# A change to a kernel

A Trainium2 kernel in Tile. Each change is traced through the code before it is run; then its result is given, and at the end why.

## The inputs

From the reference program:

~~~python
D_MODEL = 1024
BATCH = 1
SEQ = 1024
DEPTH = 1
DEC_BATCH = 8
DEC_SEQ = 4
PAST_LEN = 8192
PAGE_SIZE = 128
POOL_WINDOWS = (2, 4, 8, 16)
POOL_GROUPS = len(POOL_WINDOWS)
POOL_WIDTH = D_MODEL
POOL_GROUP_DIM = POOL_WIDTH // POOL_GROUPS
POOL_HIST = max(POOL_WINDOWS) - 1
MLSTM_WIDTH = 2 * D_MODEL
N_HEADS = 4
HEAD_DIM = MLSTM_WIDTH // N_HEADS
CONV_W = 4
PLE_DIM = 256
CHUNK = 128
EPS = 1e-6
F_BIAS_LO = 3.0
F_BIAS_HI = 6.0
SPLIT_SIZES = (POOL_WIDTH, POOL_WIDTH, 2 * MLSTM_WIDTH, MLSTM_WIDTH, MLSTM_WIDTH, MLSTM_WIDTH, 2 * N_HEADS, 2 * D_MODEL)
N_IN = sum(SPLIT_SIZES)
SPLIT_OFFSETS = tuple(int(v) for v in np.cumsum(SPLIT_SIZES)[:-1])
kernel_name = 'hybrid_pool_mlstm_decode_step'
_drawn_inputs = setup_inputs
def setup_inputs(seed: int = 0) -> dict:
    key = jax.random.key(seed)
    ks = jax.random.split(key, 32)
    def nrm(k, shape, s):
        return jax.random.normal(k, shape, jnp.float32) * s
    f_bias = jnp.linspace(F_BIAS_LO, F_BIAS_HI, N_HEADS, dtype=jnp.float32)[None, :] + nrm(ks[21], (DEPTH, N_HEADS), 0.1)
    i_bias = nrm(ks[22], (DEPTH, N_HEADS), 0.1)
    return {
        'x_prompt': nrm(ks[0], (BATCH, SEQ, D_MODEL), 1.0),
        'x_sample': nrm(ks[1], (DEC_BATCH, DEC_SEQ, D_MODEL), 1.0),
        'state_pool': nrm(ks[2], (DEPTH, DEC_BATCH, POOL_HIST, POOL_WIDTH), 1.0),
        'state_conv': nrm(ks[3], (DEPTH, DEC_BATCH, CONV_W - 1, 2 * MLSTM_WIDTH), 1.0),
        'state_mlstm_C': nrm(ks[4], (DEPTH, DEC_BATCH, N_HEADS, HEAD_DIM, HEAD_DIM), HEAD_DIM ** -0.5),
        'state_mlstm_n': nrm(ks[5], (DEPTH, DEC_BATCH, N_HEADS, HEAD_DIM), 0.1),
        'state_mlstm_m': nrm(ks[6], (DEPTH, DEC_BATCH, N_HEADS), 1.0),
        'p_prompt': nrm(ks[7], (DEPTH, BATCH, SEQ, PLE_DIM), 1.0),
        'p_sample': nrm(ks[8], (DEPTH, DEC_BATCH, DEC_SEQ, PLE_DIM), 1.0),
        'norm_w': 1.0 + nrm(ks[9], (DEPTH, D_MODEL), 0.05),
        'w_in': nrm(ks[10], (DEPTH, D_MODEL, N_IN), D_MODEL ** -0.5),
        'b_if': jnp.concatenate([i_bias, f_bias], axis=-1),
        'conv_w': nrm(ks[11], (DEPTH, CONV_W, 2 * MLSTM_WIDTH), CONV_W ** -0.5),
        'conv_b': nrm(ks[12], (DEPTH, 2 * MLSTM_WIDTH), 0.01),
        'pool_w': nrm(ks[13], (DEPTH, POOL_GROUPS, POOL_GROUP_DIM, POOL_GROUP_DIM), POOL_GROUP_DIM ** -0.5),
        'pool_scale': 1.0 + nrm(ks[14], (DEPTH, POOL_WIDTH), 0.05),
        'w_pool_down': nrm(ks[15], (DEPTH, POOL_WIDTH, D_MODEL), POOL_WIDTH ** -0.5),
        'mlstm_norm_w': 1.0 + nrm(ks[16], (DEPTH, MLSTM_WIDTH), 0.05),
        'w_mlstm_down': nrm(ks[17], (DEPTH, MLSTM_WIDTH, D_MODEL), MLSTM_WIDTH ** -0.5),
        'w_out': nrm(ks[18], (DEPTH, D_MODEL, D_MODEL), D_MODEL ** -0.5),
        'w_ple': nrm(ks[19], (DEPTH, PLE_DIM, D_MODEL), PLE_DIM ** -0.5),
        'ple_norm_w': 1.0 + nrm(ks[20], (DEPTH, D_MODEL), 0.05),
        'w_ple_gate': nrm(ks[23], (DEPTH, D_MODEL, D_MODEL), D_MODEL ** -0.5),
        'final_norm_w': 1.0 + nrm(ks[24], (D_MODEL,), 0.05),
    }
def setup_inputs(seed=0):
    import zlib
    import numpy as np
    out = dict(_drawn_inputs(seed))
    spreads = {}
    factors = {'conv_b': 2.695, 'pool_scale': 4.746, 'mlstm_norm_w': 4.308, 'ple_norm_w': 27.224}
    for name, (base, spread) in spreads.items():
        noise = np.random.default_rng([zlib.crc32(name.encode()), seed]).standard_normal(out[name].shape)
        drawn = base * np.exp(spread * noise) if base else spread * noise
        out[name] = __import__('jax').numpy.asarray(drawn.astype(out[name].dtype))
    for name, factor in factors.items():
        out[name] = (out[name] * factor).astype(out[name].dtype)
    return out
~~~

## The kernel

This version passes the check below. Parts that the changes do not touch are left out, as marked.

~~~python
from contextlib import ExitStack
import numpy as np
import concourse.bacc as bacc
import concourse.bass as bass
import concourse.tile as tile
from concourse import bass_utils, mybir
from concourse.masks import make_identity
F32 = mybir.dt.float32
F32R = mybir.dt.float32r
AF = mybir.ActivationFunctionType
ALU = mybir.AluOpType
AX = mybir.AxisListType
PSUM = bass.MemoryType.PSUM
DRAM = bass.MemoryType.DRAM
P = 128
D = 1024
T = 1024
DB, DS = 8, 4
NS = DB * DS
NT = T + NS
H, DH = 4, 512
M = H * DH
KT = D // P
L = 128
NCH = T // L
CW = NT // 3
EPS = 1e-6
NEG = -1e30
BIG = -3e38
PH = 15
PLE = 256
KSC = float(DH) ** -0.5
O_PIN, O_PZ, O_Q, O_K = 0, D, 2 * D, 2 * D + M
O_V = 2 * D + 2 * M
O_O = O_V + M
O_Z = O_O + M
O_IF = O_Z + M
O_GA = O_IF + 2 * H
O_GB = O_GA + D
RATE_A, RATE_S = 16.0, 1.85
HT = T // 2
SH = NS // 2
HH = HT + SH
CH = HH // 2
class Block:
    def __init__(self, tr, c0):
        self.tr, self.c0 = tr, c0
        self.w = [None] * 7
        self.saved = {}
        self.raw = [[], []]
        self.begin()
    def begin(self):
        pass
    def sample(self):
        pass
    def run(self, i):
        tr = self.tr
        if i == 0:
            self.chain = tr.mm2()
            self.product(self.chain, 0, True, False)
            self.save("a")
        elif i == 1:
            x = tr.mm2()
            self.product(x, 1, True, True)
            self.take(0, 0, x, "a")
        elif i == 2:
            self.d = tr.mm2()
            self.product(self.d, 2, True, False)
        elif i == 3:
            self.product(self.chain, 3, False, False)
            self.save("b")
        elif i == 4:
            self.product(self.chain, 4, False, False)
            self.save("c")
            late = self.bring(1, 1, self.d, "c")
            self.late = late
        elif i == 5:
            self.product(self.chain, 5, False, True)
            self.take(1, 0, self.chain, None)
            self.give(1, 1, self.late)
        else:
            self.product(self.d, 6, False, True)
            self.take(0, 1, self.d, "b")
            self.done()
    def take(self, fh, th, ps, other):
        self.give(fh, th, self.bring(fh, th, ps, other))
    def done(self):
        pass
OPS = ("B11", "B21", "M1", "M2", "T3", "N4", "B22")
class FeatBlock(Block):
    def load(self, f):
        if f == 0:
            self.r = self.tr.raw_w(self.tr.I["w_in"], self.c0, 0)
            self.history()
    def history(self):
        pass
    def prep(self, i):
        tr, (r1, r2) = self.tr, self.r
        tt = tr.nc.vector.tensor_tensor
        f1, f2 = slice(0, P), slice(P, 2 * P)
        if i == 0:
            self.w[0] = tr.split_w(r1[:, :, f1])
        elif i == 1:
            hi, lo = tr.split_w(r2)
            self.w[1], self.w[5] = [(hi[:, :, f], lo[:, :, f]) for f in (f1, f2)]
        elif i == 2:
            x = tr.t(tr.wp, [P, 4, 256], "wraw", bufs=tr.nraw)
            tt(out=x[:, :, f1], in0=r1[:, :, f2], in1=r2[:, :, f2], op=ALU.add)
            tt(out=x[:, :, f2], in0=r1[:, :, f1], in1=x[:, :, f1], op=ALU.subtract)
            hi, lo = tr.split_w(x)
            self.w[2], self.w[3] = [(hi[:, :, f], lo[:, :, f]) for f in (f1, f2)]
            tt(out=r1[:, :, f2], in0=r1[:, :, f1], in1=r1[:, :, f2], op=ALU.subtract)
            tt(out=r1[:, :, f1], in0=r2[:, :, f1], in1=x[:, :, f2], op=ALU.add)
        elif i == 4:
            hi, lo = tr.split_w(r1)
            self.w[6], self.w[4] = [(hi[:, :, f], lo[:, :, f]) for f in (f1, f2)]
    def product(self, ps, i, start, stop):
        (wh, wl), (ah, al) = self.w[i], self.tr.ops[OPS[i]]
        for j in range(2):
            c = slice(j * CH, (j + 1) * CH)
            for k in range(4):
                for n, (st, mv) in enumerate(((wh, ah), (wh, al), (wl, ah))):
                    self.tr.nc.tensor.matmul(ps[:, j, :CH], lhsT=st[:, k], rhs=mv[k][:, c],
                                             start=start and k == 0 and n == 0, stop=stop and k == 3 and n == 2,
                                             skip_group_check=True)
    def save(self, name):
        tr = self.tr
        self.saved[name] = tr.t(tr.gp, [P, HH], "s", bufs=tr.nsb).rearrange("p (a n) -> p a n", a=2)
        tr.nc.scalar.activation(self.saved[name], self.chain[:, :, :CH], AF.Copy)
    def out(self, dst, ps, other, func=AF.Copy):
        nc = self.tr.nc
        d = dst.rearrange("p (a n) -> p a n", a=2)
        if other is None:
            nc.scalar.activation(d, ps[:, :, :CH], func)
        else:
            nc.vector.tensor_tensor(out=d, in0=ps[:, :, :CH], in1=self.saved[other], op=ALU.add)
            if func != AF.Copy:
                nc.scalar.activation(dst, dst, func)
class TokBlock(Block):
    def __init__(self, tr, h, kind):
        self.h, self.kind = h, kind
        super().__init__(tr, {"v": O_V, "o": O_O, "z": O_Z}[kind] + h * DH)
    def begin(self):
        tr = self.tr
        self.func = {"v": AF.Copy, "o": AF.Sigmoid, "z": AF.Silu}[self.kind]
        self.dst = {"v": tr.vD, "o": tr.oD, "z": tr.zD}[self.kind][self.h]
    def load(self, f):
        for a, r in zip(self.raw, self.tr.raw_w(self.tr.I["w_in"], self.c0, f)):
            a.append(r)
    def prep(self, i):
        tr, r = self.tr, self.raw
        tt = tr.nc.vector.tensor_tensor
        if i == 2:
            self.x = tr.t(tr.wp, [P, 4, 256], "wraw", bufs=tr.nraw)
            tt(out=self.x, in0=r[0][1], in1=r[1][1], op=ALU.add)
        elif i == 3:
            tt(out=self.x, in0=r[0][0], in1=self.x, op=ALU.subtract)
        elif i == 4:
            tt(out=r[0][1], in0=r[0][0], in1=r[0][1], op=ALU.subtract)
        elif i == 6:
            tt(out=self.x, in0=r[1][0], in1=self.x, op=ALU.add)
        self.w[i] = tr.split_w((r[0][0], r[1][0], self.x, self.x, r[0][1], r[1][1], self.x)[i] if i > 1 else r[i][0])
    def product(self, ps, i, start, stop):
        (wh, wl), (ah, al) = self.w[i], self.tr.ops[OPS[i]]
        for t in range(4):
            c = slice(t * P, (t + 1) * P)
            for k in range(4):
                for n, (st, mv) in enumerate(((ah, wh), (ah, wl), (al, wh))):
                    self.tr.nc.tensor.matmul(ps[:, t // 2, t % 2 * 256:t % 2 * 256 + 256], lhsT=st[k][:, c],
                                             rhs=mv[:, k], start=start and t % 2 == 0 and k == 0 and n == 0,
                                             stop=stop and k == 3 and n == 2, skip_group_check=True)
    def save(self, name):
        tr = self.tr
        self.saved[name] = [tr.t(tr.gp, [P, HH], "s", bufs=tr.nsb)[:, :512] for _ in range(2)]
        for j, x in enumerate(self.saved[name]):
            tr.nc.scalar.activation(x, self.chain[:, j], AF.Copy)
    def sample(self):
        tr, nc = self.tr, self.tr.nc
        ps = tr.few_part(self.raw)
        part = tr.t(tr.gp, [P, 512], "part", bufs=2)
        nc.scalar.activation(part[0:64], ps[64:128], AF.Copy)
        nc.vector.tensor_tensor(out=part[0:64], in0=ps[0:64], in1=part[0:64], op=ALU.add)
        res = tr.t(tr.gp, [P, 512], "part", bufs=2)[:NS]
        nc.scalar.activation(res, part[32:64], AF.Copy)
        nc.vector.tensor_tensor(out=res, in0=part[0:32], in1=res, op=ALU.add)
        if self.kind != "v":
            nc.scalar.activation(res, res, self.func)
        nc.sync.dma_start({"v": tr.vSD, "o": tr.oSD, "z": tr.zSD}[self.kind][self.h], res)
    def bring(self, fh, th, ps, other):
        tr, nc = self.tr, self.tr.nc
        out = []
        for j in range(2):
            st = tr.t(tr.gp, [P, 3 + HH + 28], "z", bufs=tr.nz)[:, :512]
            if other is None:
                nc.scalar.activation(st, ps[:, j], self.func)
            else:
                nc.vector.tensor_tensor(out=st, in0=ps[:, j], in1=self.saved[other][j], op=ALU.add)
                if self.kind != "v":
                    nc.scalar.activation(st, st, self.func)
            out.append(st)
        return out
    def give(self, fh, th, out):
        for j, st in enumerate(out):
            r0 = th * HT + j * 2 * P
            self.tr.nc.sync.dma_start(
                self.dst[r0:r0 + 2 * P, fh * 256:(fh + 1) * 256].rearrange("(a p) n -> p a n", p=P),
                st.rearrange("p (a n) -> p a n", a=2))
class ConvBlock(FeatBlock):
    def __init__(self, tr, h, kind, g):
        self.h, self.isq, self.g = h, kind == "q", g
        super().__init__(tr, (O_Q if self.isq else O_K) + h * DH + g * 256)
    def begin(self):
        self.f0 = (0 if self.isq else 16) + self.h * 4 + self.g * 2
        self.cols = slice(self.f0 * P, (self.f0 + 2) * P)
        self.last = {}
    def history(self):
        tr, nc, g = self.tr, self.tr.nc, self.tr.gp
        self.new = tr.t(g, [P, 2, 27], "new", bufs=2)
        self.hist = tr.t(g, [P, 2, 24], "hist", bufs=2)
        h1 = tr.t(g, [P, 512], "part", bufs=2)[:24, :256]
        nc.sync.dma_start(h1, tr.I["state_conv"][:, :, self.cols].rearrange("b j f -> (b j) f"))
        ps = tr.miscps()
        for f in range(2):
            nc.tensor.transpose(ps[:, f * 24:(f + 1) * 24], h1[:, f * P:(f + 1) * P], tr.ident[:24, :24])
        nc.scalar.activation(self.hist, ps[:, :48].rearrange("p (f r) -> p f r", f=2), AF.Copy)
    def bring(self, fh, th, ps, other):
        z = self.tr.t(self.tr.gp, [P, 3 + HH + 28], "z", bufs=self.tr.nz)
        self.out(z[:, 3:3 + HH], ps, other)
        return z
    def give(self, f, th, z):
        tr, nc, g = self.tr, self.tr.nc, self.tr.gp
        ft = self.f0 + f
        wc = lambda i: tr.cw[:, i, ft:ft + 1]
        b4 = lambda x, n: x.rearrange("p (b t) -> p b t", t=n)
        zs, samp = b4(z[:, 3 + HH:], 7), b4(z[:, 3 + HT:3 + HH], DS)
        if th == 0:
            nc.gpsimd.memset(z[:, 0:3], 0.0)
            self.last[f] = tr.t(g, [P, 3], "zc", bufs=6)
            nc.gpsimd.tensor_copy(self.last[f], z[:, HT:HT + 3])
        else:
            nc.gpsimd.tensor_copy(z[:, 0:3], self.last[f])
            nc.gpsimd.tensor_copy(self.new[:, f, 0:3], z[:, HT:HT + 3])
        nc.scalar.activation(zs[:, :, 0:3], b4(self.hist[:, f, 12 * th:12 * th + 12], 3), AF.Copy)
        nc.scalar.activation(zs[:, :, 3:7], samp, AF.Copy)
        nc.gpsimd.tensor_copy(b4(self.new[:, f, 3 + 12 * th:15 + 12 * th], 3), samp[:, :, 1:4])
        tot = HH + 28
        acc = tr.t(g, [P, 3 + HH + 28], "z", bufs=tr.nz)[:, 3:]
        nc.scalar.activation(acc, z[:, 3:], AF.Identity, scale=wc(3), bias=tr.cb[:, ft:ft + 1])
        for o in range(3):
            nc.vector.scalar_tensor_tensor(out=acc, in0=z[:, o:o + tot], scalar=wc(o), in1=acc, op0=ALU.mult,
                                           op1=ALU.add)
        dst = (tr.qs if self.isq else tr.ks)[:, ft % 16, th * SH:(th + 1) * SH]
        nc.scalar.activation(b4(dst, DS), b4(acc[:, HH:], 7)[:, :, 3:7], AF.Silu)
        nc.scalar.activation(acc[:, :HT], acc[:, :HT], AF.Silu)
        nc.sync.dma_start(tr.qkD[self.h][:, (0 if self.isq else 4) + ft % 4, th * HT:(th + 1) * HT], acc[:, :HT])
    def done(self):
        tr, nc, O = self.tr, self.tr.nc, self.tr.O
        ps = tr.miscps()
        for f in range(2):
            nc.tensor.transpose(ps[:27, f * P:(f + 1) * P], self.new[:, f, :], tr.ident)
        st = tr.t(tr.gp, [P, 512], "part", bufs=2)[:27, :256]
        nc.scalar.activation(st, ps[:27, :256], AF.Copy)
        nc.sync.dma_start(O["new_conv_prompt"][:, self.cols], st[0:3, :])
        nc.sync.dma_start(O["new_conv_sample"][:, :, self.cols].rearrange("b t f -> (b t) f"), st[3:27, :])
class Trunk:
    def __init__(self, ctx, nc, tc, I, O):
        self.ctx, self.nc, self.tc, self.I, self.O = ctx, nc, tc, I, O
        self.n = 0
        self.bg = None
    def pool(self, name, side="left"):
        st = ExitStack()
        kw = dict(reuse_waits="tile")
        p = st.enter_context(self.tc.tile_pool(name=name, bufs=1, side=side, **kw))
        return p, st
    def t(self, pool, shape, tag, dt=F32, bufs=1):
        self.n += 1
        return pool.tile(list(shape), dt, name=f"{tag}_{self.n}", tag=tag, bufs=bufs)
    def mmps(self):
        return self.t(self.ps, [P, 512], "mm", bufs=self.nmm)
    def mm2(self):
        return self.t(self.ps, [P, 2, 512], "mm2", bufs=3)
    def miscps(self):
        return self.t(self.ps, [P, 512], "misc", bufs=self.nmisc)
    def hi(self, out, in_, scale=None):
        if scale is None:
            self.nc.scalar.activation(out, in_, AF.Copy)
        else:
            self.nc.scalar.activation(out, in_, AF.Identity, scale=scale)
    def lo(self, out, in_, hi, scale=None):
        if scale is None:
            self.nc.vector.tensor_tensor(out=out, in0=in_, in1=hi.bitcast(F32), op=ALU.subtract)
        else:
            self.nc.vector.scalar_tensor_tensor(out=out, in0=in_, scalar=scale, in1=hi.bitcast(F32),
                                                op0=ALU.mult, op1=ALU.subtract)
    def mm3(self, ps, sh, sl, mh, ml, start, stop):
        mm = self.nc.tensor.matmul
        mm(ps, lhsT=sh, rhs=mh, start=start, stop=False)
        mm(ps, lhsT=sh, rhs=ml, start=False, stop=False)
        mm(ps, lhsT=sl, rhs=mh, start=False, stop=stop)
    def rstd(self, pool, ss, n, rows=P):
        nc = self.nc
        ms = self.t(pool, [P, 1], "rs_ms", bufs=3)
        nc.vector.tensor_scalar(out=ms[:rows], in0=ss, scalar1=1.0 / n, scalar2=EPS, op0=ALU.mult, op1=ALU.add)
        r = self.t(pool, [P, 1], "rs_r", bufs=3)
        nc.gpsimd.tensor_tensor(out=r[:rows], in0=ms[:rows], in1=self.mhalf[:rows], op=ALU.pow)
        return r[:rows]
    def load_w(self, ap, n, scale=None):
# ... lines 308 to 310 left out
        for k0 in range(0, kt, 4):
            kk = min(4, kt - k0)
            raw = self.t(self.wp, [P, 4, 256], "wraw", bufs=self.nraw)
            nc.sync.dma_start(raw[:, :kk, :n], ap[k0 * P:(k0 + kk) * P].rearrange("(k p) n -> p k n", p=P))
            hi = self.t(self.wp, [P, 4, 256], "whi", F32R, bufs=3)
# ... lines 316 to 327 left out
    def few(self, ps, rows, w):
        kt = len(w)
        for k in range(kt):
            g = slice(32 * (k % 4), 32 * (k % 4) + 32)
            self.nc.tensor.matmul(ps[g, :], lhsT=rows[:, k, :], rhs=w[k][2], start=k < 4, stop=k >= kt - 4)
    def sum4(self, out, ps, pool, groups=4):
        nc = self.nc
        n = out.shape[-1]
        tmp = self.t(pool, [NS, 3, 256], "part")
        for g in range(1, groups):
            nc.scalar.activation(tmp[:, g - 1, :n], ps[32 * g:32 * g + 32, :], AF.Copy)
        nc.vector.tensor_tensor(out=out, in0=ps[0:NS, :], in1=tmp[:, 0, :n], op=ALU.add)
        for g in range(2, groups):
            nc.vector.tensor_tensor(out=out, in0=out, in1=tmp[:, g - 1, :n], op=ALU.add)
# ... lines 342 to 354 left out
    def feed(self, gen, rate):
        self.bg, self.rate, self.acc = gen, rate, 0.0
    def tick(self):
        if self.bg is None:
            return
        self.acc += self.rate
        while self.acc >= 1.0 and self.bg is not None:
            self.acc -= 1.0
            if next(self.bg, None) is None:
                self.bg = None
    def drain(self):
        while self.bg is not None:
            if next(self.bg, None) is None:
                self.bg = None
    def consts(self):
        nc, I = self.nc, self.I
        c = self.cp
        self.ident = self.t(c, [P, P], "ident")
# ... lines 373 to 383 left out
        nc, I = self.nc, self.I
# ... lines 385 to 394 left out
        ps = self.miscps()
# ... lines 396 to 421 left out
    def norm_in(self, first):
        nc, I = self.nc, self.I
# ... lines 424 to 431 left out
        tiles = [xa[i // 2][:, i % 2, :] for i in range(4)]
        for i in range(4):
            nc.sync.dma_start(tiles[i], I["x_prompt"][i * P:(i + 1) * P, :])
        nc.sync.dma_start(xs[:NS], I["x_sample"])
        v0 = self.t(g, [P, 512], "part", bufs=2)[:8, :P]
        nc.sync.dma_start(v0, I["norm_w"].rearrange("(a b) -> a b", b=P))
        def norm(i, x, rows):
            ss = self.t(g, [P, 1], "xss", bufs=3)
            if i % 3 == 1:
                nc.vector.scalar_tensor_tensor(out=junk[:rows, i % 2], in0=x[:rows], scalar=1.0, in1=x[:rows],
                                               op0=ALU.mult, op1=ALU.mult, accum_out=ss[:rows])
            else:
                nc.scalar.activation(junk[:rows, i % 2], x[:rows], AF.Square, accum_out=ss[:rows])
            r = self.rstd(g, ss[:rows], D, rows)
            nc.vector.tensor_scalar(out=x[:rows], in0=x[:rows], scalar1=r, scalar2=None, op0=ALU.mult)
        def turned(xs, ps, k):
            for a, x in enumerate(xs):
                nc.tensor.transpose(ps[:, a * P:(a + 1) * P], x[:, k * P:(k + 1) * P], self.ident)
            return ps
        def both(hi, lo, src, scale=None):
            self.hi(hi, src, scale)
            self.lo(lo, src, hi, scale)
# ... lines 454 to 456 left out
        ps = self.miscps()
        nc.tensor.transpose(ps[:, :8], v0, self.ident[:8, :8])
        nc.vector.tensor_copy(self.nw, ps[:, :8])
        early, late = slice(0, HT), slice(HH, HH + HT)
        r1, r2 = [], []
        for k in range(KT):
            if k % 2 == 0:
                two = self.mm2()
            ps = turned(tiles, two[:, k % 2], k)
            nw = self.nw[:, k:k + 1]
# ... lines 467 to 470 left out
            else:
                nc.vector.tensor_scalar(out=r, in0=ps, scalar1=nw, scalar2=None, op0=ALU.mult)
            (r1 if k < 4 else r2).append(r)
        ps = self.miscps()
        for k in range(KT):
            nc.tensor.transpose(ps[:, k * NS:(k + 1) * NS], xs[:NS, k * P:(k + 1) * P], self.ident[:NS, :NS])
        v = ps[:, :KT * NS].rearrange("p (k t) -> p k t", t=NS)
        hs = self.hs
# ... lines 479 to 481 left out
        first()
        xb = [self.t(self.wp, [P, D], "wraw", bufs=self.nraw) for i in range(4)]
        for i in range(4):
            nc.sync.dma_start(xb[i], I["x_prompt"][(4 + i) * P:(5 + i) * P, :])
# ... lines 486 to 489 left out
        n4 = [[], []]
        tt = lambda: self.t(g, [P, HH], "s", bufs=self.nsb)[:, :HT]
        samp = slice(HH + HT, NT)
        s11, s21, s12, s22 = hs[:, :4, :SH], hs[:, 4:, :SH], hs[:, :4, SH:], hs[:, 4:, SH:]
        both(self.hh[:, 4:, samp], self.hl[:, 4:, samp], s22)
        sums = self.t(g, [P, HH], "s", bufs=self.nsb)[:, :4 * 4 * SH].rearrange("p (i k t) -> p i k t", i=4, k=4)
        vtt = nc.vector.tensor_tensor
        vtt(out=sums[:, 0], in0=s12, in1=s11, op=ALU.subtract)
# ... lines 498 to 503 left out
        for k in range(4):
            nw, nw2 = self.nw[:, k:k + 1], self.nw[:, k + 4:k + 5]
            two = self.mm2()
            ps = turned(xb, two[:, 0], k)
            b12 = tt()
            nc.scalar.activation(b12, ps, AF.Identity, scale=nw)
            a = tt()
            vtt(out=a, in0=b12, in1=r1[k], op=ALU.subtract)
            both(self.hh[:, k, late], self.hl[:, k, late], a)
            ps = turned(xb, two[:, 1], k + 4)
            both(self.hh[:, k + 4, late], self.hl[:, k + 4, late], ps, nw2)
            b = tt()
            nc.vector.scalar_tensor_tensor(out=b, in0=ps, scalar=nw2, in1=b12, op0=ALU.mult, op1=ALU.subtract)
            both(t3[0][:, k, :HT], t3[1][:, k, :HT], b)
            c = tt()
            nc.vector.scalar_tensor_tensor(out=c, in0=b, scalar=-1.0, in1=r1[k], op0=ALU.mult, op1=ALU.subtract)
            both(m2[0][:, k, :HT], m2[1][:, k, :HT], c)
            e = tt()
            vtt(out=e, in0=c, in1=r2[k], op=ALU.add)
            hi, lo = [self.t(xp, [P, HH], f"n4{x}{k}", F32R) for x in "hl"]
            both(hi[:, :HT], lo[:, :HT], e)
            both(hi[:, HT:], lo[:, HT:], sums[:, 3, k])
            n4[0].append(hi)
            n4[1].append(lo)
        part = lambda x, k0, s: [x[:, k, s] for k in range(k0, k0 + 4)]
        early, late = slice(0, HH), slice(HH, NT)
        self.ops = dict(B11=(part(self.hh, 0, early), part(self.hl, 0, early)),
                        B21=(part(self.hh, 4, early), part(self.hl, 4, early)),
                        B22=(part(self.hh, 4, late), part(self.hl, 4, late)),
                        M1=(part(self.hh, 0, late), part(self.hl, 0, late)),
                        T3=[[x[:, k] for k in range(4)] for x in t3],
                        M2=[[x[:, k] for k in range(4)] for x in m2], N4=n4)
    def plain_h(self):
        nc = self.nc
        for k in range(4):
            e, l = slice(0, HH), slice(HH, NT)
            hh, hl = self.hh[:, k], self.hl[:, k]
            x = self.t(self.gp, [P, HH], "s", bufs=self.nsb)
            nc.vector.tensor_tensor(out=x, in0=hh[:, e].bitcast(F32), in1=hl[:, e].bitcast(F32), op=ALU.add)
            nc.vector.tensor_tensor(out=x, in0=x, in1=hh[:, l].bitcast(F32), op=ALU.add)
            nc.vector.tensor_tensor(out=x, in0=x, in1=hl[:, l].bitcast(F32), op=ALU.add)
            self.hi(hh[:, l], x)
            self.lo(hl[:, l], x, hh[:, l])
    def raw_w(self, w, c0, f, ks=(0, 1)):
        out = []
        for k in ks:
            r = self.t(self.wp, [P, 4, 256], "wraw", bufs=self.nraw)
            c = c0 + 256 * f
            self.nc.sync.dma_start(r, w[k * 512:(k + 1) * 512, c:c + 256].rearrange("(k p) n -> p k n", p=P))
            out.append(r)
        return out
    def split_w(self, raw):
        hi = self.t(self.wp, [P, 4, 256], "whi", F32R, bufs=3)
        lo = self.t(self.wp, [P, 4, 256], "wlo", F32R, bufs=3)
        hi, lo = hi[:, :, :raw.shape[2]], lo[:, :, :raw.shape[2]]
        self.hi(hi, raw)
        self.lo(lo, raw, hi)
        return hi, lo
    def steps(self, blocks):
        todo = [(b, i) for b in blocks for i in range(7)]
        made = 0
        for n, (b, i) in enumerate(todo):
            while made < min(len(todo), n + (2 if n < 2 else 3)):
                x, j = todo[made]
                if j == 0:
                    x.load(0)
                if j == 1:
                    x.load(1)
                if j == 4:
                    x.sample()
                x.prep(j)
                made += 1
            b.run(i)
            yield True
    def few_part(self, raw):
        ps = self.miscps()
        for f in range(2):
            for k in range(KT):
                g = slice(32 * (k % 4), 32 * (k % 4) + 32)
                self.nc.tensor.matmul(ps[g, f * 256:(f + 1) * 256], lhsT=self.hs[:, k, :],
                                      rhs=raw[k // 4][f][:, k % 4, :], start=k < 4, stop=k >= 4)
        return ps
    def gate_rows(self):
        nc, I, g = self.nc, self.I, self.gp
        raw = self.t(g, [P, 3 + HH + 28], "z", bufs=self.nz)[:, :KT * 8].rearrange("p (k n) -> p k n", k=KT)
        nc.sync.dma_start(raw, I["w_in"][:, O_IF:O_IF + 8].rearrange("(k p) n -> p k n", p=P))
        wg = self.t(self.wp, [P, KT, P], "whi", F32R, bufs=3)
        nc.gpsimd.memset(wg.bitcast(F32), 0.0)
        self.hi(wg[:, :, 0:8], raw)
        self.lo(wg[:, :, 32:40], raw, wg[:, :, 0:8])
        self.g8D = self.t(self.dp, [8, NT], "g8D")
        for j in range(4):
            s = slice(j * CH, (j + 1) * CH)
            if j % 2 == 0:
                two = self.mm2()
            ps = two[:, j % 2, :CH]
            for k in range(KT):
                for x in range(2):
                    nc.tensor.matmul(ps, lhsT=wg[:, k], rhs=self.hmov[k][x][:, s], start=k == 0 and x == 0,
                                     stop=k == KT - 1 and x == 1)
            g8 = self.t(g, [P, 3 + HH + 28], "z", bufs=self.nz)[:8, :CH]
            nc.scalar.activation(g8, ps[32:40], AF.Copy)
            nc.vector.tensor_tensor(out=g8, in0=ps[0:8], in1=g8, op=ALU.add)
            n = CH if j % 2 == 0 else HT - CH
            t0 = j // 2 * HT + j % 2 * CH
            nc.sync.dma_start(self.g8D[:, t0:t0 + n], g8[:, :n])
            if j % 2:
                nc.sync.dma_start(self.g8D[:, T + j // 2 * SH:T + (j // 2 + 1) * SH], g8[:, n:])
    def gates(self):
        nc, I, O = self.nc, self.I, self.O
        a, d, c = self.ap_, self.dp, self.cp2
        gD = self.g8D
        R, W = H * NCH, L + DS
# ... lines 617 to 620 left out
        for x, t_ in ((0, gi), (1, gf)):
# ... lines 622 to 624 left out
            nc.sync.dma_start(bif[:, x:x + 1], I["b_if"][4 * x:4 * x + 4].unsqueeze(1).to_broadcast([4, NCH]))
        nc.sync.dma_start(m0, I["state_mlstm_m"].rearrange("b h -> h b"), allow_slow_non_contiguous=True)
        nc.vector.tensor_scalar(out=gi, in0=gi, scalar1=bif[:, 0:1], scalar2=None, op0=ALU.add)
        nc.vector.tensor_scalar(out=gf, in0=gf, scalar1=bif[:, 1:2], scalar2=None, op0=ALU.add)
# ... lines 629 to 636 left out
        on = self.t(a, [R, W], "gon")
# ... lines 638 to 643 left out
        nc.vector.tensor_tensor_scan(out=m[:, L:], data0=lf[:, L:], data1=gi[:, L:], initial=m0, op0=ALU.add,
                                     op1=ALU.max)
        nc.sync.dma_start(O["new_m_sample"].rearrange("b h -> h b"), m[:, W - 1:W], allow_slow_non_contiguous=True)
        ps = self.miscps()
        for x, v in ((0, b), (1, m)):
            nc.tensor.matmul(ps[0:1, x * R:(x + 1) * R], lhsT=v[:, L - 1:L], rhs=self.ident[:R, :R], start=True,
                             stop=True)
        en = self.t(a, [1, 2, H, NCH], "gen")
        nc.vector.tensor_copy(en, ps[0:1, :2 * R].rearrange("p (x h c) -> p x h c", x=2, h=H))
# ... lines 653 to 666 left out
        ps = self.miscps()
        for i in range(3):
            nc.tensor.matmul(ps[:R, i:i + 1], lhsT=rows[:, i].rearrange("p h c -> p (h c)"), rhs=self.ones[0:1, :],
                             start=True, stop=True)
        mcs = self.t(a, [R, 3], "gmc")
        nc.vector.tensor_copy(mcs, ps[:R, 0:3])
        mc = mcs[:, 0:1]
        yield True
        nc.vector.scalar_tensor_tensor(out=m[:, :L], in0=b[:, :L], scalar=mc, in1=m[:, :L], op0=ALU.add, op1=ALU.max)
        bm = self.t(a, [R, W], "gbm")
# ... lines 677 to 682 left out
        dec = self.t(a, [R, 2], "gdec")
        for x, s, prev, last in ((0, slice(0, L), mcs[:, 1:2], mcs[:, 2:3]),
                                 (1, slice(L, W), m0, bm[:, W - 1:W])):
            nc.scalar.activation(g[:, s], bm[:, s], AF.Exp, bias=prev)
            nc.scalar.activation(w[:, s], av[:, s], AF.Exp, bias=last)
            nc.scalar.activation(dec[:, x:x + 1], last, AF.Exp, bias=prev)
        nc.scalar.activation(e, m, AF.Exp, scale=-1.0)
        bmD = self.t(d, [R, L], "bmD")
# ... lines 691 to 695 left out
        nc.sync.dma_start(dD, dec)
        for i, x in enumerate((bm, g, w, av, e)):
            nc.sync.dma_start(sD[i], x[:, L:])
        self.dec = self.t(c, [P, R, 2], "dec")
# ... lines 700 to 703 left out
        ps = self.miscps()
# ... lines 705 to 775 left out
        ps = self.miscps()
# ... lines 777 to 802 left out
        made = self.attn_ahead(*pairs[0])
# ... lines 804 to 878 left out
    def attn_turn(self, h, c, o):
        nc = self.nc
        ps = self.miscps()
        for d in range(4):
            nc.tensor.transpose(ps[:, d * P:(d + 1) * P], o[:, d * P:(d + 1) * P], self.ident)
        ht = self.t(self.atp, [P, 4, P], "t2k", bufs=3)
        nc.scalar.activation(ht, ps.rearrange("p (d f) -> p d f", d=4), AF.Copy)
        nc.sync.dma_start(self.hcD[h][:, :, c * L:(c + 1) * L], ht)
    def attn_out(self, h):
        nc, O = self.nc, self.O
        for d in range(4):
            nc.sync.dma_start(O["new_C_prompt"][h, d * P:(d + 1) * P, :].rearrange("p (a n) -> p a n", a=2),
                              self.C[:, d, :, 0:256])
        ps = self.miscps()
        nc.tensor.transpose(ps[:4, :P], self.C[:, :, 0, 256], self.ident)
        st = self.t(self.atp, [4, P], "nst")
        nc.scalar.activation(st, ps[:4, :P], AF.Copy)
        nc.sync.dma_start(O["new_n_prompt"][h].rearrange("(d p) -> d p", p=P), st)
    def sample(self):
        nc, I, O = self.nc, self.I, self.O
# ... lines 899 to 901 left out
        ps = self.miscps()
# ... lines 903 to 914 left out
        ps = self.miscps()
# ... lines 916 to 945 left out
        ps = self.miscps()
# ... lines 947 to 1003 left out
        ps = self.miscps()
# ... lines 1005 to 1008 left out
    def pool_branch(self):
        nc, I, O = self.nc, self.I, self.O
        a = self.pp
        HW = PH + DS
        UW = PH + HT - CH + DB // 2 * HW
# ... lines 1014 to 1025 left out
                def ev(j, ps, z=z):
                    s = slice(j * CW, (j + 1) * CW)
                    nc.scalar.activation(z[:, s], ps[:, :CW], AF.Silu)
# ... lines 1029 to 1090 left out
                def ev(j, ps, z=sz[f], ft=ft):
                    s = slice(j * CW, (j + 1) * CW)
                    nc.vector.scalar_tensor_tensor(out=z[:, s], in0=ps[:, :CW], scalar=self.pscale[:, ft:ft + 1],
                                                   in1=z[:, s], op0=ALU.mult, op1=ALU.mult)
# ... lines 1095 to 1106 left out
    def merge_gates(self, groups):
        nc, I = self.nc, self.I
        for gg in groups:
            x, g = gg // 4, gg % 4
            w = self.load_w(I["w_in"][:, O_GA + gg * 256:O_GA + (gg + 1) * 256], 256)
            for f in range(2):
                z = self.t(self.pp, [P, NT], "sz", bufs=2)
                def ev(j, ps, z=z):
                    s = slice(j * CW, (j + 1) * CW)
                    nc.scalar.activation(z[:, s], ps[:, :CW], AF.Sigmoid)
                self.fm(w, f, self.hmov, ev)
                nc.sync.dma_start(self.sgD[x][g * 2 + f], z)
    def split(self, raw, slot, n=NT):
        pool = self.mpA if slot == "A" else self.mpB
        hi = self.t(pool, [P, NT], "mvh" + slot, F32R, bufs=4)
        lo = self.t(pool, [P, NT], "mvl" + slot, F32R, bufs=4)
        v = (lambda x: x) if n == NT else self.halves
        self.hi(v(hi), v(raw))
        self.lo(v(lo), v(raw), v(hi))
        return hi, lo
    @staticmethod
    def halves(x, part=slice(0, HT)):
        return x.rearrange("p (a n) -> p a n", a=2)[:, :, part]
    def hc_tiles(self, pool, k0, slot, tag="draw"):
        out = []
        for k in range(k0, k0 + 4):
            raw = self.t(pool, [P, NT], tag, bufs=2)
            self.nc.sync.dma_start(self.halves(raw), self.hcD[k // 4][:, k % 4, :].rearrange("p (a n) -> p a n", a=2))
            out.append(self.split(raw, slot, T))
        return out
    def hc_sample(self, tiles, k0):
        for k, (hi, lo) in enumerate(tiles, k0):
            raw = self.hcS[:, k // 4, k % 4, :].rearrange("p (a n) -> p a n", a=2)
            s = slice(HT, HH)
            self.hi(self.halves(hi, s), raw)
            self.lo(self.halves(lo, s), raw, self.halves(hi, s))
    def downs(self, first):
        nc, I = self.nc, self.I
# ... lines 1145 to 1164 left out
                    def ev(j, ps, ft=ft, half=half, sb=sb):
                        s = slice(j * CW, (j + 1) * CW)
                        if half == 0:
                            nc.scalar.activation(bm[ft][:, s], ps[:, :CW], AF.Copy)
                            return
                        nc.vector.tensor_tensor(out=bm[ft][:, s], in0=ps[:, :CW], in1=bm[ft][:, s], op=ALU.add)
                        nc.vector.tensor_tensor(out=bm[ft][:, s], in0=bm[ft][:, s], in1=sb[:, s], op=ALU.mult)
# ... lines 1172 to 1185 left out
                def ev(j, ps, ft=ft, sa=sa):
                    s = slice(j * CW, (j + 1) * CW)
                    nc.vector.tensor_tensor(out=sa[:, s], in0=ps[:, :CW], in1=sa[:, s], op=ALU.mult)
                    nc.vector.tensor_tensor(out=bm[ft][:, s], in0=bm[ft][:, s], in1=sa[:, s], op=ALU.add)
# ... lines 1190 to 1193 left out
    def tail_out(self):
        nc, I, O = self.nc, self.I, self.O
# ... lines 1196 to 1219 left out
        for g in range(4):
# ... lines 1221 to 1230 left out
            for i in range(8):
                ps = self.mmps()
                for k in range(KT):
                    mh, ml = self.mmov[k]
                    t0 = i * P + i // 4 * SH
                    cols = slice(t0, t0 + P)
                    self.mm3(ps[:, :256], mh[:, cols], ml[:, cols], w[k][0], w[k][1], k == 0, k == KT - 1)
                nc.vector.tensor_tensor(out=x2[i][:, c], in0=ps[:, :256], in1=x2[i][:, c], op=ALU.add)
                self.square(i, g)
                if g == 3 and i < 3:
                    self.xn.append(self.norm_t(i, f))
    def square(self, i, g):
        nc, f = self.nc, self.fp
        n = P if i < 8 else NS
        junk = self.t(f, [P, 256], "junk")
        nc.scalar.activation(junk[:n], self.x2[i][:n, g * 256:(g + 1) * 256], AF.Square,
                             accum_out=self.ss[:n, i, g:g + 1])
    def rows_rstd(self, i):
        nc, f = self.nc, self.fp
        n = P if i < 8 else NS
        ss = self.t(f, [P, 1], "ss", bufs=3)
        nc.vector.tensor_reduce(out=ss[:n], in_=self.ss[:n, i, :], axis=AX.X, op=ALU.add)
        return self.rstd(f, ss[:n], D, n)
    def norm_t(self, i, pool):
# ... lines 1255 to 1264 left out
        for k0 in range(0, KT, 4):
            ps = self.miscps()
            for k in range(4):
                nc.tensor.transpose(ps[:, k * P:k * P + n], xn[:n, (k0 + k) * P:(k0 + k + 1) * P], self.ident[:n, :n])
            v = ps.rearrange("p (k r) -> p k r", k=4)[:, :, :n]
            if i == 8:
# ... lines 1271 to 1276 left out
    def tail_ple(self):
        nc, I, O = self.nc, self.I, self.O
# ... lines 1279 to 1283 left out
        for g in range(4):
# ... lines 1285 to 1289 left out
            for i in range(8):
                ps = self.mmps()
                sg = self.t(l, [P, 256], "sg", bufs=2)
                cols = slice(i * P, (i + 1) * P)
                xh, xl = self.xn[i]
                for k in range(KT):
                    self.mm3(ps[:, :256], xh[:, k], xl[:, k], w[k][0], w[k][1], k == 0, k == KT - 1)
                for k in range(2):
                    self.mm3(ps[:, 256:], self.peh[:, k, cols], self.pel[:, k, cols], wp[k][0], wp[k][1], k == 0,
                             k == 1)
                nc.scalar.activation(sg, ps[:, :256], AF.Sigmoid)
# ... lines 1301 to 1329 left out
    def run(self):
        ctx, tc = self.ctx, self.tc
        def psum(name, mm, misc):
            st = ExitStack()
            self.nmm, self.nmisc = mm, misc
            self.ps = st.enter_context(tc.tile_pool(name=name, bufs=1, space=PSUM, reuse_waits="tile"))
            return st
        _ps = psum("psA", 0, 2)
        self.dp = ctx.enter_context(tc.tile_pool(name="dram", bufs=1, space=DRAM))
        d = self.dp
        self.qkD = [self.t(d, [P, 8, T], f"qkD{h}") for h in range(H)]
        self.vD = [self.t(d, [T, DH], f"vD{h}") for h in range(H)]
        self.oD = [self.t(d, [T, DH], f"oD{h}") for h in range(H)]
        self.zD = [self.t(d, [T, DH], f"zD{h}") for h in range(H)]
        self.hcD = [self.t(d, [P, 4, T], f"hcD{h}") for h in range(H)]
        self.vSD = self.t(d, [H, NS, DH], "vSD")
        self.oSD = self.t(d, [H, NS, DH], "oSD")
        self.zSD = self.t(d, [H, NS, DH], "zSD")
        self.actD = [self.t(d, [P, NT], f"actD{k}") for k in range(KT)]
        self.sgD = [[self.t(d, [P, NT], f"sgD{x}{k}") for k in range(KT)] for x in range(2)]
        self.cp, _c = self.pool("const")
        self.qs = self.t(self.cp, [P, 16, NS], "qs")
        self.ks = self.t(self.cp, [P, 16, NS], "ks")
        self.consts()
        self.hp, _h = self.pool("hT", "right")
        self.xp, _x = self.pool("sums", "right")
        self.wp, _w = self.pool("weights1")
        self.gp, _g = self.pool("gemm")
        self.nraw, self.nsb, self.nz = 7, 5, 7
        blocks = []
        for h in range(H):
            for kind in "qvkoz":
                if kind in "qk":
                    blocks += [ConvBlock(self, h, kind, g) for g in range(2)]
                else:
                    blocks.append(TokBlock(self, h, kind))
        count = 7 * len(blocks)
        blocks = self.steps(blocks)
        def first():
            early = lambda x, k0: [x[:, k, :HH] for k in range(k0, k0 + 4)]
            self.ops = dict(B11=(early(self.hh, 0), early(self.hl, 0)), B21=(early(self.hh, 4), early(self.hl, 4)))
            next(blocks)
            next(blocks)
        self.norm_in(first)
        for n, _ in enumerate(blocks):
            if n == count - 2 - 4:
                self.plain_h()
                self.gate_rows()
        _g.close()
        _w.close()
        _x.close()
        _ps.close()
        _ps = psum("ps", 2, 2)
        self.cp2, _c2 = self.pool("const2")
        self.hcS = self.t(self.cp2, [P, H, 4, NS], "hcS")
        self.wp, _w = self.pool("weights2")
        self.nraw = 2
        self.mk, _m = self.pool("mask", "right")
        self.masks()
        _m.close()
        self.ap_, _a = self.pool("gates", "right")
        gates = self.gates()
        self.pp, _p = self.pool("gates2")
        _s = []
# ... lines 1394 to 1432 left out
        _mb.close()
        self.lp, _l = self.pool("last", "right")
        self.tail_ple()
        for st in (_l, _f, _w, _c2, _c, _ps):
            st.close()
INS = dict(x_prompt=(T, D), x_sample=(NS, D), state_pool=(DB, PH, D), state_conv=(DB, 3, 2 * M),
# ... lines 1439 to 1442 left out
OUTS = dict(y_prompt=((T, D), (1, T, D)), y_sample=((NS, D), (DB, DS, D)),
# ... lines 1444 to 1448 left out
def kernel(**inputs):
    nc = bacc.Bacc("TRN2", target_bir_lowering=False, num_devices=1)
    I = {k: nc.dram_tensor(k, s, F32, kind="ExternalInput").ap() for k, s in INS.items()}
    O = {k: nc.dram_tensor(k, s, F32, kind="ExternalOutput").ap() for k, (s, _) in OUTS.items()}
    with tile.TileContext(nc, schedule_with_timeline_sim=True) as tc, ExitStack() as ctx:
        Trunk(ctx, nc, tc, I, O).run()
    arrays = {k: np.ascontiguousarray(np.asarray(inputs[k]).reshape(s)) for k, s in INS.items()}
    res = bass_utils.run_bass_kernel_spmd(nc, [arrays], core_ids=[0]).results[0]
    return tuple(np.asarray(res[k]).reshape(s) for k, (_, s) in OUTS.items())
~~~

## The check

Each version is built for the chip and then run in the instruction-level simulator with its race detector on. The run must end, and the outputs must be finite and agree with the reference within bounds. A version can fail by a data race, a semaphore race, a deadlock, NaN or inf, wrong values, a read of memory that it has not written, or a refusal by the build. The simulator fills memory that was never written with NaN and refuses most reads of bytes that still belong to an earlier tile. Tile gives a tile its slot at its first write; tiles of one tag take their slots in the order in which the code first writes them, while other ready work may be reordered; a deadlock over slots is found when the kernel is built. The race detector takes semaphore waits and drains, with what follows from them, as order. Queue order serves between TensorE's matmuls and transposes, except in the row-tile case below; on another engine it does not order a compute instruction's write after an earlier compute instruction's read, whatever the distance. It also counts as data races, when nothing orders them, two engines on one PSUM bank and 32-partition quadrant, reads included; two matmuls from different row tiles of one tiling mode into one bank and quadrant; and two Pool instructions in which different Q7 cores both read or both write the same 16 partitions, the cores being counted from each operand's start partition. A wait on an engine's compute instruction covers its earlier compute instructions. Most reads of SBUF or PSUM bytes last written under another tensor's name are refused, padding included.

## Change 1, to the kernel above

~~~diff
--- before.py
+++ after.py
@@ -43,9 +43,10 @@
 HH = HT + SH
 CH = HH // 2
 class Block:
+    order = ("a", "d", "b", "00", "c", "01", "10")
     def __init__(self, tr, c0):
         self.tr, self.c0 = tr, c0
-        self.w = [None] * 7
+        self.w = {}
         self.saved = {}
         self.raw = [[], []]
         self.begin()
@@ -55,65 +56,66 @@
         pass
     def run(self, i):
         tr = self.tr
-        if i == 0:
+        if i == "a":
             self.chain = tr.mm2()
-            self.product(self.chain, 0, True, False)
-            self.save("a")
-        elif i == 1:
+            self.product(self.chain, i, True, False)
+            self.save(i, self.chain)
+        elif i == "d":
+            self.d = tr.mm2()
+            self.product(self.d, i, True, False)
+            self.save(i, self.d)
+        elif i == "b":
+            self.product(self.chain, i, False, False)
+            self.save(i, self.chain)
+        elif i == "00":
             x = tr.mm2()
-            self.product(x, 1, True, True)
+            self.product(x, i, True, True)
             self.take(0, 0, x, "a")
-        elif i == 2:
-            self.d = tr.mm2()
-            self.product(self.d, 2, True, False)
-        elif i == 3:
-            self.product(self.chain, 3, False, False)
-            self.save("b")
-        elif i == 4:
-            self.product(self.chain, 4, False, False)
-            self.save("c")
-            late = self.bring(1, 1, self.d, "c")
-            self.late = late
-        elif i == 5:
-            self.product(self.chain, 5, False, True)
+        elif i == "c":
+            self.product(self.chain, i, False, False)
+            self.late = self.bring(1, 1, self.chain, "d")
+        elif i == "01":
+            self.product(self.d, i, False, True)
+            self.take(0, 1, self.d, "b")
+        else:
+            self.product(self.chain, i, False, True)
             self.take(1, 0, self.chain, None)
             self.give(1, 1, self.late)
-        else:
-            self.product(self.d, 6, False, True)
-            self.take(0, 1, self.d, "b")
             self.done()
     def take(self, fh, th, ps, other):
         self.give(fh, th, self.bring(fh, th, ps, other))
     def done(self):
         pass
-OPS = ("B11", "B21", "M1", "M2", "T3", "N4", "B22")
+OPS = {"a": "B11", "00": "B21", "d": "M1", "b": "M2", "c": "T3", "10": "N4", "01": "B22"}
 class FeatBlock(Block):
     def load(self, f):
         if f == 0:
             self.r = self.tr.raw_w(self.tr.I["w_in"], self.c0, 0)
-            self.history()
-    def history(self):
+            self.history_load()
+    def history_load(self):
         pass
     def prep(self, i):
         tr, (r1, r2) = self.tr, self.r
         tt = tr.nc.vector.tensor_tensor
         f1, f2 = slice(0, P), slice(P, 2 * P)
-        if i == 0:
-            self.w[0] = tr.split_w(r1[:, :, f1])
-        elif i == 1:
-            hi, lo = tr.split_w(r2)
-            self.w[1], self.w[5] = [(hi[:, :, f], lo[:, :, f]) for f in (f1, f2)]
-        elif i == 2:
+        if i == "a":
+            self.w["a"] = tr.split_w(r1[:, :, f1])
+        elif i == "00":
+            self.w["00"] = tr.split_w(r2[:, :, f1])
+        elif i == "10":
+            self.w["10"] = tr.split_w(r2[:, :, f2])
+        elif i == "d":
             x = tr.t(tr.wp, [P, 4, 256], "wraw", bufs=tr.nraw)
             tt(out=x[:, :, f1], in0=r1[:, :, f2], in1=r2[:, :, f2], op=ALU.add)
             tt(out=x[:, :, f2], in0=r1[:, :, f1], in1=x[:, :, f1], op=ALU.subtract)
             hi, lo = tr.split_w(x)
-            self.w[2], self.w[3] = [(hi[:, :, f], lo[:, :, f]) for f in (f1, f2)]
+            self.w["d"], self.w["b"] = [(hi[:, :, f], lo[:, :, f]) for f in (f1, f2)]
+            self.x = x
+        elif i == "c":
             tt(out=r1[:, :, f2], in0=r1[:, :, f1], in1=r1[:, :, f2], op=ALU.subtract)
-            tt(out=r1[:, :, f1], in0=r2[:, :, f1], in1=x[:, :, f2], op=ALU.add)
-        elif i == 4:
+            tt(out=r1[:, :, f1], in0=r2[:, :, f1], in1=self.x[:, :, f2], op=ALU.add)
             hi, lo = tr.split_w(r1)
-            self.w[6], self.w[4] = [(hi[:, :, f], lo[:, :, f]) for f in (f1, f2)]
+            self.w["01"], self.w["c"] = [(hi[:, :, f], lo[:, :, f]) for f in (f1, f2)]
     def product(self, ps, i, start, stop):
         (wh, wl), (ah, al) = self.w[i], self.tr.ops[OPS[i]]
         for j in range(2):
@@ -123,10 +125,10 @@
                     self.tr.nc.tensor.matmul(ps[:, j, :CH], lhsT=st[:, k], rhs=mv[k][:, c],
                                              start=start and k == 0 and n == 0, stop=stop and k == 3 and n == 2,
                                              skip_group_check=True)
-    def save(self, name):
+    def save(self, name, ps):
         tr = self.tr
         self.saved[name] = tr.t(tr.gp, [P, HH], "s", bufs=tr.nsb).rearrange("p (a n) -> p a n", a=2)
-        tr.nc.scalar.activation(self.saved[name], self.chain[:, :, :CH], AF.Copy)
+        tr.nc.scalar.activation(self.saved[name], ps[:, :, :CH], AF.Copy)
     def out(self, dst, ps, other, func=AF.Copy):
         nc = self.tr.nc
         d = dst.rearrange("p (a n) -> p a n", a=2)
@@ -150,16 +152,17 @@
     def prep(self, i):
         tr, r = self.tr, self.raw
         tt = tr.nc.vector.tensor_tensor
-        if i == 2:
+        if i == "d":
             self.x = tr.t(tr.wp, [P, 4, 256], "wraw", bufs=tr.nraw)
             tt(out=self.x, in0=r[0][1], in1=r[1][1], op=ALU.add)
-        elif i == 3:
+        elif i == "b":
             tt(out=self.x, in0=r[0][0], in1=self.x, op=ALU.subtract)
-        elif i == 4:
+        elif i == "c":
             tt(out=r[0][1], in0=r[0][0], in1=r[0][1], op=ALU.subtract)
-        elif i == 6:
+        elif i == "01":
             tt(out=self.x, in0=r[1][0], in1=self.x, op=ALU.add)
-        self.w[i] = tr.split_w((r[0][0], r[1][0], self.x, self.x, r[0][1], r[1][1], self.x)[i] if i > 1 else r[i][0])
+        self.w[i] = tr.split_w(r[0][0] if i == "a" else r[1][0] if i == "00" else r[0][1] if i == "c" else
+                               r[1][1] if i == "10" else self.x)
     def product(self, ps, i, start, stop):
         (wh, wl), (ah, al) = self.w[i], self.tr.ops[OPS[i]]
         for t in range(4):
@@ -169,11 +172,11 @@
                     self.tr.nc.tensor.matmul(ps[:, t // 2, t % 2 * 256:t % 2 * 256 + 256], lhsT=st[k][:, c],
                                              rhs=mv[:, k], start=start and t % 2 == 0 and k == 0 and n == 0,
                                              stop=stop and k == 3 and n == 2, skip_group_check=True)
-    def save(self, name):
+    def save(self, name, ps):
         tr = self.tr
         self.saved[name] = [tr.t(tr.gp, [P, HH], "s", bufs=tr.nsb)[:, :512] for _ in range(2)]
         for j, x in enumerate(self.saved[name]):
-            tr.nc.scalar.activation(x, self.chain[:, j], AF.Copy)
+            tr.nc.scalar.activation(x, ps[:, j], AF.Copy)
     def sample(self):
         tr, nc = self.tr, self.tr.nc
         ps = tr.few_part(self.raw)
@@ -213,15 +216,21 @@
         self.f0 = (0 if self.isq else 16) + self.h * 4 + self.g * 2
         self.cols = slice(self.f0 * P, (self.f0 + 2) * P)
         self.last = {}
+    def history_load(self):
+        tr, nc, g = self.tr, self.tr.nc, self.tr.gp
+        self.h1 = tr.t(g, [P, 512], "part", bufs=2)[:24, :256]
+        nc.sync.dma_start(self.h1, tr.I["state_conv"][:, :, self.cols].rearrange("b j f -> (b j) f"))
+    def run(self, i):
+        if i == "00":
+            self.history()
+        super().run(i)
     def history(self):
         tr, nc, g = self.tr, self.tr.nc, self.tr.gp
         self.new = tr.t(g, [P, 2, 27], "new", bufs=2)
         self.hist = tr.t(g, [P, 2, 24], "hist", bufs=2)
-        h1 = tr.t(g, [P, 512], "part", bufs=2)[:24, :256]
-        nc.sync.dma_start(h1, tr.I["state_conv"][:, :, self.cols].rearrange("b j f -> (b j) f"))
         ps = tr.miscps()
         for f in range(2):
-            nc.tensor.transpose(ps[:, f * 24:(f + 1) * 24], h1[:, f * P:(f + 1) * P], tr.ident[:24, :24])
+            nc.tensor.transpose(ps[:, f * 24:(f + 1) * 24], self.h1[:, f * P:(f + 1) * P], tr.ident[:24, :24])
         nc.scalar.activation(self.hist, ps[:, :48].rearrange("p (f r) -> p f r", f=2), AF.Copy)
     def bring(self, fh, th, ps, other):
         z = self.tr.t(self.tr.gp, [P, 3 + HH + 28], "z", bufs=self.tr.nz)
@@ -235,7 +244,7 @@
         zs, samp = b4(z[:, 3 + HH:], 7), b4(z[:, 3 + HT:3 + HH], DS)
         if th == 0:
             nc.gpsimd.memset(z[:, 0:3], 0.0)
-            self.last[f] = tr.t(g, [P, 3], "zc", bufs=6)
+            self.last[f] = tr.t(g, [P, 3], "zc", bufs=3)
             nc.gpsimd.tensor_copy(self.last[f], z[:, HT:HT + 3])
         else:
             nc.gpsimd.tensor_copy(z[:, 0:3], self.last[f])
@@ -560,16 +569,15 @@
         self.lo(lo, raw, hi)
         return hi, lo
     def steps(self, blocks):
-        todo = [(b, i) for b in blocks for i in range(7)]
+        blocks[0].order = ("a", "00", "d", "b", "c", "01", "10")
+        todo = [(b, n, i) for b in blocks for n, i in enumerate(b.order)]
         made = 0
-        for n, (b, i) in enumerate(todo):
+        for n, (b, _, i) in enumerate(todo):
             while made < min(len(todo), n + (2 if n < 2 else 3)):
-                x, j = todo[made]
-                if j == 0:
-                    x.load(0)
-                if j == 1:
-                    x.load(1)
-                if j == 4:
+                x, k, j = todo[made]
+                if k < 2:
+                    x.load(k)
+                if k == 4:
                     x.sample()
                 x.prep(j)
                 made += 1
@@ -1355,7 +1363,7 @@
         self.xp, _x = self.pool("sums", "right")
         self.wp, _w = self.pool("weights1")
         self.gp, _g = self.pool("gemm")
-        self.nraw, self.nsb, self.nz = 7, 5, 7
+        self.nraw, self.nsb, self.nz = 7, 6, 7
         blocks = []
         for h in range(H):
             for kind in "qvkoz":
~~~

### Trace

**Step 1. The hunks.**
- `Block.order`, `self.w = {}`: steps are named; order is a, d, b, 00, c, 01, 10.
- `Block.run`: `mm2` order becomes chain, d, x; M1 is saved (tag `s`) and the (1,1) quadrant comes from the chain.
- `OPS` becomes a dict.
- `FeatBlock`: `load` calls `history_load`; `prep` splits r2 in two halves; `self.x` is kept (tags `whi`, `wlo`, `wraw`).
- `save(name, ps)` in both classes; the `TokBlock.prep` keys.
- `ConvBlock`: the DMA of h1 (tag `part`) is early, transposes and `new`/`hist` at "00".
- `zc` goes from 6 to 3 slots; `nsb` from 5 to 6.
- `steps`: block 0 gets its own order; `load(k)` for k < 2, `sample` at k == 4.

**Step 2. Is the arithmetic the same?** The chain holds a, then a+b, a+b+c, a+b+c+10. Before, (1,1) was `self.d` (M1) plus saved a+b+c; now it is chain a+b+c plus saved M1. (0,1) is d+01 plus saved a+b, with `save("b")` already run. (0,0) is x plus saved a. (1,0) is the full chain. `OPS` maps a, 00, d, b, c, 10, 01 to the old operands at 0, 1, 2, 3, 4, 5, 6. All four sums agree.

**Step 3. Weights.** Feat: "d" reads r1, r2 and writes only x. "c" rewrites r1 from r1, r2 and `self.x[:, :, f2]`. r2 is never written, so the late splits "00" and "10" see original data. Tok: d makes x = r01+r11, b makes x = r00−x, c makes r01 = r00−r01, 01 makes x = r10+x, 10 takes r11. b precedes 01 in the order, so x is right. `sample` is called before `prep("c")`, so `few_part` reads r01 unmodified; all four raws came with k = 0 and 1, and `load(1)` precedes `prep("d")`.

**Step 4. PSUM accumulation.** Does saving d mid-group break 01? "d" starts with `start` at k 0; "01" has start False. No other `first_mm` lands in d's two banks while it lives, and the Trainium skill's PSUM page says ScalarE does not change the written bits and allows a synchronised read of a partial sum. The read by ACT and the next matmul are accesses to one tile, which Tile orders. For Tok, the second 256 columns find cleared bits and overwrite, as `t % 2 == 0` sets.

**Step 5. `mm2`, 3 slots.** Within a block chain, d and x take three. x is free after 00, d after 01, chain after 10. The next block's chain needs x's slot, its d needs d's, its x needs the chain's: all released earlier in code. In `norm_in`, after block 0's a and 00, only the chain lives; `two` has two slots.

**Step 6. Block 0 and `ops`.** `first` offers only B11 and B21, then calls `next` twice. `blocks[0].order` is set before `todo`, so the runs are a and 00. n=0 preps a, 00; n=1 preps d, which needs no operand of h. "d" runs after `self.ops` is full. Closed.

**Step 7. `whi`/`wlo`, 3 slots.** An ordinary Feat block splits S1(a), S2(d,b), S3(00), S4(c,01), S5(10). Before run b, S4 is prepared and S1 is done. Before run c, S5 comes and S2, S3 are done. Before 01, a' joins S4, S5: three. Before 10, d' needs S4, freed by 01. Tok holds steps n, n+1, n+2: three. Block 0: a, 00, d fill three; before run d, c comes with a free; before run c, 10 comes with 00 free. Every release depends only on earlier code.

**Step 8. `wraw`, 7 slots.** r2 now lives until `prep("10")` and x until `prep("c")`. In `norm_in` after `first`, r1, r2 and x are all held, and four `xb` follow: 3+4 = 7, exactly full. The `xs` and `xa` allocations are in left-out lines, but their printed reads precede `first()`, except that `junk` may serve later; its two rows of D do not fit a 4096-byte `wraw` tile. The next `wraw` tile comes after block 0's c. Tok uses 4+1, and its successor loads after its `prep("10")`, so no cycle.

**Step 9. `s`, 6 slots.** Is Tok short? a, d, b save 2 each, six live before 00 frees a; then c frees d and 01 frees b. The next a' is saved after 10. Five would have locked; six suffices. In `norm_in` `sums` holds one, leaving five. `plain_h` comes after index 3 of the last block ("00"): a's two slots are free, so its four x tiles rotate.

**Step 10. `plain_h` position.** It overwrites `hh[:, k, late]` for k < 4, which is M1. M1's only user, "d", is at index 1. The remaining c, 01, 10 use T3, B22 (k ≥ 4) and N4. `gate_rows` takes one `whi` beside c and 01, and one `mm2` beside chain and d; both are released by its own matmuls.

**Step 11. `part`, `new`, `hist`.** h1 is loaded before the previous block's 01 and freed at this block's 00. In between, `done` of a conv predecessor takes the other slot; a Tok predecessor's two `sample` tiles are released earlier, and a Tok successor samples after h1 is gone. `self.h1` rows 0:24 are written by the DMA before the transposes. `hist` and `new` exist before the first `give`, since `history()` runs ahead of `super().run("00")`. `done` follows all four gives, so all 27 columns of `new` are written.

**Step 12. `zc`, 3 slots, and `z`.** last[0] lives from 00 to 01, last[1] from 10 to the give of (1,1) right after. At most two are live. With rotation, slot reuse is three tiles away; between an old Pool read and the new write, DVE waits for Pool's `z[:, 0:3]`, ACT for DVE, and Pool for later ACT or DVE output in `z`. Tok's z: two late, two for 01, two for 10, six of seven, freed by DMAs.

**Step 13. SBUF space.** `s` grows by 2112 bytes; `zc` gives back about 96. Printed tags sum to hh/hl 67584 (by inference from their indices), sums 50688, weights 53248, s 12672, z 15652, part 4096, qs/ks 4096, small ones about 1.3 KB: roughly 209.3 KB against about 212,992 bytes. `ident`, conv constants and `hs` add perhaps 2 KB. `consts` and part of `norm_in` are left out, so the total cannot be formed. The printed sum stays under the limit, though closely.

**Step 14. Weighing.** No ordering, slot or value fault was found. The riskiest new access is the late read of saved M1 in `self.bring(1, 1, self.chain, "d")`, closed by `self.save(i, self.d)` with six `s` slots. The residual risk is space from unseen tiles, met at build. The forecast is that the version passes.

Verdict before the run: it passes the check (chance of passing: 80 in 100).

### Result

The version passed the check. It also gave the right result on a Trainium2 chip.

## Why change 1 passed

A near version deadlocked:

~~~text
DeadlockException: Deadlock detected!
Tile s_1162_10095 (needed by I-10096, InstTensorTensor from kernel.py::551) is waiting for a slot of tag 's' of pool 'gemm' (bufs=6); all of that tag's slots are held by s_1148_9952, s_1149_9953, s_1153_10009, s_1154_10010, s_1160_10091, s_1161_10092.
If the tiles on a line above must be live at the same time, raise bufs= for their tag or give some of them another tag.
  line 1461, in kernel: with tile.TileContext(nc, schedule_with_timeline_sim=True) as tc, ExitStack() as ctx:
~~~

From that version to this one:

~~~diff
--- before.py
+++ after.py
@@ -1381,5 +1381,5 @@
         self.norm_in(first)
         for n, _ in enumerate(blocks):
-            if n == count - 2 - 5:
+            if n == count - 2 - 4:
                 self.plain_h()
                 self.gate_rows()
~~~

The easiest place to break is tag `s` in the last block, a `TokBlock`, whose `save` takes two tiles. In the order a, d, b, 00, the saves of a, d and b fill all six slots; `self.take(0, 0, x, "a")` in step "00" is what releases a's pair.

`plain_h` takes an `s` tile for each of four k. Two `next(blocks)` calls precede the enumeration, so `n == count - 2 - 4` follows global step `count - 4`, index 3, which is "00". Only d's and b's four tiles are then live, and two slots rotate.

With `count - 2 - 5` the call follows index 2, "b". The message shows it: s_1162_10095, needed by an InstTensorTensor, waits while s_1148, s_1149, s_1153, s_1154, s_1160 and s_1161 hold all six slots. They are the pairs of a, d and b: the counter in the names skips three between the first two pairs (the `whi` and `wlo` of `prep("00")` and d's `mm2`) and five before the third (one `misc` and two `part` of `sample`, then the `whi` and `wlo` of `prep("c")`). The read that frees a is written later, behind `gate_rows`, whose `mm2` and `z` tiles must be first written before those of step "00". Those tiles read `self.hmov`; its definition is left out, but if it is `hh` and `hl`, the second `two` waits for `plain_h`, so the read of a cannot be moved ahead and the slot never comes. The deciding rule comes from the message: a tile waits for a slot of its tag. Tag order, in `mm2` and `z` rather than in `s`, makes that wait permanent.

The parent kernel has the same `- 4`; there a was consumed in step 1, so only b's two of five slots were held. Overwriting M1 is also safe: its reader, "d", is index 1.

The trace in hindsight. The forecast was right. Step 9 decided it: six slots with a, d and b saved, a freed at "00", and `plain_h` placed after "00". It counted the very state on which the near version stopped. Its "Five would have locked" does not follow: without `plain_h` in between, the matmuls of "00" and the adds that read a do not depend on b's save, and could be scheduled ahead of it.

Step 10 is false in "both are released by its own matmuls": that holds for the one `whi` tile (`gate_rows` takes no `wlo` tile), but each `mm2` tile of `gate_rows` is last read by `nc.scalar.activation` and `nc.vector.tensor_tensor`.

Step 8 partly rested on left-out lines of `norm_in`, and step 13 could not form the space total; the pass settles both, since the build found space and no slot cycle.

To carry over. When a reordering keeps more saved tiles of one tag live, recount the live tiles at every other user of that tag, and find the exact step after which a call placed by a step count runs.
